# Visit order of the four residual quarters in the output projections, norms, sigmoids and per-layer embedding

A Trainium2 kernel in raw Bass, reviewed for correctness before it was run.

## The reference

~~~python
import math
import jax
import jax.numpy as jnp
from jax import lax
import numpy as np
D_MODEL = 1024
BATCH = 1
SEQ = 256
DEPTH = 2
PLE_DIM = 256
EPS = 1e-6
N_ATTN_HEADS = 8
N_BUCKETS = 32
MAX_DISTANCE = 128
SC_WIDTH = D_MODEL // 2
CONV_WIDTH = 3
SWA_HEADS = N_ATTN_HEADS
SWA_KV_HEADS = 2
SWA_HEAD_DIM = (D_MODEL // 2) // SWA_HEADS
SWA_WINDOW = 128
SWA_BLOCK = 128
SWA_Q_WIDTH = SWA_HEADS * SWA_HEAD_DIM
SWA_KV_WIDTH = SWA_KV_HEADS * SWA_HEAD_DIM
D_IN_EVEN = 3 * SC_WIDTH + SWA_Q_WIDTH + 2 * SWA_KV_WIDTH
MOBA_HEADS = N_ATTN_HEADS
MOBA_HEAD_DIM = D_MODEL // MOBA_HEADS
MOBA_BLOCK = 256
MOBA_TOPK = 3
MOBA_Q_CHUNK = 32
D_FF = ((8 * D_MODEL // 3 + 127) // 128) * 128
N_EXPERTS = 8
TOP_K = 2
D_FF_EXPERT = 7 * D_MODEL // 2
N_EVEN = (DEPTH + 1) // 2
N_ODD = DEPTH // 2
kernel_name = "hybrid_conv_swa_moba_moe_trunk"
def rms_norm(x, g):
    xf = x.astype(jnp.float32)
    y = xf * lax.rsqrt(jnp.mean(xf * xf, axis=-1, keepdims=True) + EPS)
    return (y * g.astype(jnp.float32)).astype(x.dtype)
def t5_bucket(dist):
    d = jnp.maximum(dist, 0).astype(jnp.int32)
    max_exact = N_BUCKETS // 2
    scaled = jnp.log(jnp.maximum(d, max_exact).astype(jnp.float32) / max_exact) / math.log(MAX_DISTANCE / max_exact)
    large = jnp.minimum(max_exact + (scaled * (N_BUCKETS - max_exact)).astype(jnp.int32), N_BUCKETS - 1)
    return jnp.where(d < max_exact, d, large)
def short_conv_mixer(b_gate, c_gate, u, conv_w):
    cu = c_gate * u
    y = lax.conv_general_dilated(
        cu, conv_w[:, None, :].astype(cu.dtype), window_strides=(1,),
        padding=[(CONV_WIDTH - 1, 0)], dimension_numbers=("NWC", "WIO", "NWC"),
        feature_group_count=cu.shape[-1])
    return b_gate * y
def sliding_window_attention(q, k, v, sinks, rel_bias):
    bsz, seq, n_h, hd = q.shape
    n_kv = k.shape[2]
    grp = n_h // n_kv
    nb = seq // SWA_BLOCK
    blk = SWA_BLOCK
    qb = q.reshape(bsz, nb, blk, n_kv, grp, hd)
    def band(t):
        tb = t.reshape(bsz, nb, blk, n_kv, hd)
        prev = jnp.concatenate([jnp.zeros_like(tb[:, :1]), tb[:, :-1]], axis=1)
        return jnp.concatenate([prev, tb], axis=2)
    kw, vw = band(k), band(v)
    logits = jnp.einsum("bnqkgd,bnjkd->bnkgqj", qb, kw,
                        preferred_element_type=jnp.float32) * (hd ** -0.5)
    qi = jnp.arange(blk)[:, None]
    kj = jnp.arange(2 * blk)[None, :]
    diff = qi - kj + blk
    kpos = jnp.arange(nb)[:, None, None] * blk - blk + kj[None]
    valid = (diff >= 0)[None] & (diff < SWA_WINDOW)[None] & (kpos >= 0)
    bias = rel_bias[t5_bucket(diff)].astype(jnp.float32)
    bias = bias.transpose(2, 0, 1).reshape(n_kv, grp, blk, 2 * blk)
    logits = jnp.where(valid[None, :, None, None], logits + bias, -jnp.inf)
    sink = jnp.broadcast_to(sinks.astype(jnp.float32).reshape(1, 1, n_kv, grp, 1, 1),
                            logits.shape[:-1] + (1,))
    probs = jax.nn.softmax(jnp.concatenate([logits, sink], axis=-1), axis=-1)[..., :-1]
    out = jnp.einsum("bnkgqj,bnjkd->bnqkgd", probs.astype(v.dtype), vw)
    return out.reshape(bsz, seq, n_h * hd)
def moba_attention(q, k, v, rel_bias):
    bsz, seq, n_h, hd = q.shape
    bs = MOBA_BLOCK
    s_pad = ((seq + bs - 1) // bs) * bs
    pad = [(0, 0), (0, s_pad - seq), (0, 0), (0, 0)]
    q, k, v = jnp.pad(q, pad), jnp.pad(k, pad), jnp.pad(v, pad)
    nblk = s_pad // bs
    topk = min(MOBA_TOPK, nblk)
    scale = hd ** -0.5
    kb = k.reshape(bsz, nblk, bs, n_h, hd)
    kmean = jnp.mean(kb.astype(jnp.float32), axis=2)
    gate = jnp.einsum("bshd,bnhd->bhsn", q.astype(jnp.float32), kmean)
    qblk = jnp.arange(s_pad) // bs
    past = jnp.arange(nblk)[None, :] < qblk[:, None]
    gate = jnp.where(past[None, None], gate, -jnp.inf)
    _, sel = lax.top_k(gate, topk)
    sel_valid = sel < qblk[None, None, :, None]
    kbh = kb.transpose(0, 3, 1, 2, 4)
    vbh = v.reshape(bsz, nblk, bs, n_h, hd).transpose(0, 3, 1, 2, 4)
    bi = jnp.arange(bsz)[:, None, None, None]
    hi = jnp.arange(n_h)[None, :, None, None]
    hi5 = jnp.arange(n_h)[None, :, None, None, None]
    qc_len = MOBA_Q_CHUNK
    n_chunks = s_pad // qc_len
    def chunk(c):
        start = c * qc_len
        qc = lax.dynamic_slice_in_dim(q, start, qc_len, axis=1)
        selc = lax.dynamic_slice_in_dim(sel, start, qc_len, axis=2)
        validc = lax.dynamic_slice_in_dim(sel_valid, start, qc_len, axis=2)
        kg = kbh[bi, hi, selc]
        vg = vbh[bi, hi, selc]
        qpos = start + jnp.arange(qc_len)
        kpos_sel = selc[..., None] * bs + jnp.arange(bs)
        d_sel = qpos[None, None, :, None, None] - kpos_sel
        l_sel = jnp.einsum("bqhd,bhqtjd->bhqtj", qc, kg,
                           preferred_element_type=jnp.float32) * scale
        l_sel = l_sel + rel_bias[t5_bucket(d_sel), hi5].astype(jnp.float32)
        l_sel = jnp.where(validc[..., None], l_sel, -jnp.inf)
        l_sel = l_sel.reshape(bsz, n_h, qc_len, topk * bs)
        own = start // bs
        ko = lax.dynamic_slice_in_dim(k, own * bs, bs, axis=1)
        vo = lax.dynamic_slice_in_dim(v, own * bs, bs, axis=1)
        d_own = qpos[:, None] - (own * bs + jnp.arange(bs))[None, :]
        l_own = jnp.einsum("bqhd,bjhd->bhqj", qc, ko,
                           preferred_element_type=jnp.float32) * scale
        l_own = l_own + rel_bias[t5_bucket(d_own)].astype(jnp.float32).transpose(2, 0, 1)[None]
        l_own = jnp.where((d_own >= 0)[None, None], l_own, -jnp.inf)
        probs = jax.nn.softmax(jnp.concatenate([l_sel, l_own], axis=-1), axis=-1).astype(v.dtype)
        p_sel, p_own = probs[..., : topk * bs], probs[..., topk * bs:]
        out = jnp.einsum("bhqj,bhqjd->bqhd", p_sel, vg.reshape(bsz, n_h, qc_len, topk * bs, hd))
        return out + jnp.einsum("bhqj,bjhd->bqhd", p_own, vo)
    outs = lax.map(chunk, jnp.arange(n_chunks))
    out = outs.transpose(1, 0, 2, 3, 4).reshape(bsz, s_pad, n_h * hd)
    return out[:, :seq]
def swiglu(x, w_gate, w_up, w_down):
    return (jax.nn.silu(x @ w_gate) * (x @ w_up)) @ w_down
def moe_swiglu(x, w_router, w_gate, w_up, w_down):
    logits = (x @ w_router).astype(jnp.float32)
    top_vals, top_idx = lax.top_k(logits, TOP_K)
    top_w = jax.nn.softmax(top_vals, axis=-1)
    gates = jnp.sum(jax.nn.one_hot(top_idx, N_EXPERTS, dtype=jnp.float32) * top_w[..., None], axis=-2)
    out = jnp.zeros_like(x)
    for e in range(N_EXPERTS):
        out = out + gates[..., e:e + 1].astype(x.dtype) * swiglu(x, w_gate[e], w_up[e], w_down[e])
    return out
def per_layer_embedding(h, p_i, g, w_gate, w_proj):
    return h + jax.nn.sigmoid(rms_norm(h, g) @ w_gate) * (p_i @ w_proj)
def setup_inputs(seed: int = 0) -> dict:
    key = jax.random.key(seed)
    ks = iter(jax.random.split(key, 40))
    f32 = jnp.float32
    def dense(shape, fan_in):
        return jax.random.normal(next(ks), shape, f32) * (fan_in ** -0.5)
    def gain(shape):
        return 1.0 + 0.05 * jax.random.normal(next(ks), shape, f32)
    return {
        "x": jax.random.normal(next(ks), (BATCH, SEQ, D_MODEL), f32),
        "p": jax.random.normal(next(ks), (DEPTH, BATCH, SEQ, PLE_DIM), f32),
        "rel_bias": 0.5 * jax.random.normal(next(ks), (N_BUCKETS, N_ATTN_HEADS), f32),
        "final_norm": gain((D_MODEL,)),
        "e_norm_mix": gain((N_EVEN, D_MODEL)),
        "e_w_in": dense((N_EVEN, D_MODEL, D_IN_EVEN), D_MODEL),
        "e_conv_w": dense((N_EVEN, CONV_WIDTH, SC_WIDTH), CONV_WIDTH),
        "e_sinks": 0.5 * jax.random.normal(next(ks), (N_EVEN, SWA_HEADS), f32),
        "e_w_out": dense((N_EVEN, SC_WIDTH + SWA_Q_WIDTH, D_MODEL), SC_WIDTH + SWA_Q_WIDTH),
        "e_norm_ffn": gain((N_EVEN, D_MODEL)),
        "e_ffn_gate": dense((N_EVEN, D_MODEL, D_FF), D_MODEL),
        "e_ffn_up": dense((N_EVEN, D_MODEL, D_FF), D_MODEL),
        "e_ffn_down": dense((N_EVEN, D_FF, D_MODEL), D_FF),
        "e_norm_ple": gain((N_EVEN, D_MODEL)),
        "e_ple_gate": dense((N_EVEN, D_MODEL, D_MODEL), D_MODEL),
        "e_ple_proj": dense((N_EVEN, PLE_DIM, D_MODEL), PLE_DIM),
        "o_norm_mix": gain((N_ODD, D_MODEL)),
        "o_w_qkv": dense((N_ODD, D_MODEL, 3 * D_MODEL), D_MODEL),
        "o_w_o": dense((N_ODD, D_MODEL, D_MODEL), D_MODEL),
        "o_norm_ffn": gain((N_ODD, D_MODEL)),
        "o_router": dense((N_ODD, D_MODEL, N_EXPERTS), D_MODEL),
        "o_exp_gate": dense((N_ODD, N_EXPERTS, D_MODEL, D_FF_EXPERT), D_MODEL),
        "o_exp_up": dense((N_ODD, N_EXPERTS, D_MODEL, D_FF_EXPERT), D_MODEL),
        "o_exp_down": dense((N_ODD, N_EXPERTS, D_FF_EXPERT, D_MODEL), D_FF_EXPERT),
        "o_norm_ple": gain((N_ODD, D_MODEL)),
        "o_ple_gate": dense((N_ODD, D_MODEL, D_MODEL), D_MODEL),
        "o_ple_proj": dense((N_ODD, PLE_DIM, D_MODEL), PLE_DIM),
    }
def reference(x, p, rel_bias, final_norm,
              e_norm_mix, e_w_in, e_conv_w, e_sinks, e_w_out,
              e_norm_ffn, e_ffn_gate, e_ffn_up, e_ffn_down,
              e_norm_ple, e_ple_gate, e_ple_proj,
              o_norm_mix, o_w_qkv, o_w_o, o_norm_ffn, o_router,
              o_exp_gate, o_exp_up, o_exp_down,
              o_norm_ple, o_ple_gate, o_ple_proj):
    bsz, seq, _ = x.shape
    splits_even = [SC_WIDTH, 2 * SC_WIDTH, 3 * SC_WIDTH, 3 * SC_WIDTH + SWA_Q_WIDTH,
                   3 * SC_WIDTH + SWA_Q_WIDTH + SWA_KV_WIDTH]
    h = x
    for i in range(DEPTH):
        j = i // 2
        if i % 2 == 0:
            z = rms_norm(h, e_norm_mix[j]) @ e_w_in[j]
            b_gate, c_gate, u, q, k, v = jnp.split(z, splits_even, axis=-1)
            a_out = short_conv_mixer(b_gate, c_gate, u, e_conv_w[j])
            b_out = sliding_window_attention(
                q.reshape(bsz, seq, SWA_HEADS, SWA_HEAD_DIM),
                k.reshape(bsz, seq, SWA_KV_HEADS, SWA_HEAD_DIM),
                v.reshape(bsz, seq, SWA_KV_HEADS, SWA_HEAD_DIM),
                e_sinks[j], rel_bias)
            h = h + jnp.concatenate([a_out, b_out], axis=-1) @ e_w_out[j]
            h = h + swiglu(rms_norm(h, e_norm_ffn[j]), e_ffn_gate[j], e_ffn_up[j], e_ffn_down[j])
            h = per_layer_embedding(h, p[i], e_norm_ple[j], e_ple_gate[j], e_ple_proj[j])
        else:
            qkv = rms_norm(h, o_norm_mix[j]) @ o_w_qkv[j]
            q, k, v = jnp.split(qkv, 3, axis=-1)
            shp = (bsz, seq, MOBA_HEADS, MOBA_HEAD_DIM)
            c_out = moba_attention(q.reshape(shp), k.reshape(shp), v.reshape(shp), rel_bias)
            h = h + c_out @ o_w_o[j]
            h = h + moe_swiglu(rms_norm(h, o_norm_ffn[j]), o_router[j],
                               o_exp_gate[j], o_exp_up[j], o_exp_down[j])
            h = per_layer_embedding(h, p[i], o_norm_ple[j], o_ple_gate[j], o_ple_proj[j])
    return rms_norm(h, final_norm)
_drawn_inputs = setup_inputs
def setup_inputs(seed=0):
    import zlib
    import numpy as np
    out = dict(_drawn_inputs(seed))
    spreads = {}
    factors = {'e_sinks': 4.742, 'o_norm_ple': 66.872, 'e_norm_ple': 3.262, 'o_norm_mix': 2.96}
    for name, (base, spread) in spreads.items():
        noise = np.random.default_rng([zlib.crc32(name.encode()), seed]).standard_normal(out[name].shape)
        drawn = base * np.exp(spread * noise) if base else spread * noise
        out[name] = jnp.asarray(drawn.astype(out[name].dtype))
    for name, factor in factors.items():
        out[name] = (out[name] * factor).astype(out[name].dtype)
    return out
~~~

## The kernel before

This version passed the check below.

Parts that the change does not touch are left out, as marked.

~~~python
from contextlib import ExitStack
import numpy as np
import concourse.bass as bass
from concourse import mybir
F32 = mybir.dt.float32
F32R = mybir.dt.float32r
I32 = mybir.dt.int32
ALU = mybir.AluOpType
ACT = mybir.ActivationFunctionType
AX = mybir.AxisListType.X
P = 128
SEQ, D, HEADS, BUCKETS, PLE = 256, 1024, 8, 32, 256
TT = SEQ // P
KC = D // P
EPS = 1e-6
HALF = 512
MASKED = -1e30
DIAGS = 3 * P
SC = D // 2
SWA_D, SWA_KV, SWA_WINDOW = 64, 2, 128
MOBA_D = D // HEADS
D_FF = 2816
PAIRS = D_FF // (2 * P)
EXPERTS, TOP_K, D_FFE = 8, 2, 3584
BLOCKS = D_FFE // HALF
EXTRA = 3
JOBS = EXPERTS + EXTRA
TILE = 2048
RAW, SPLIT = 6, 3
Q0_T, KV_T, CONV_T = 0, 2, 3
OUT0_T = 9
FFN_T = 13
PLE0_T = FFN_T + 3 * PAIRS
QKV_T = PLE0_T + 5
OUT1_T = QKV_T + 3 * HEADS // 2
PROJ1_T = OUT1_T + 4
MOE_T = PROJ1_T + 1
JOB_TILES = 6 * BLOCKS
GATE1_T = MOE_T
assert JOB_TILES % RAW == 0 and RAW % SPLIT == 0
C_IDENT, C_TRI, C_IOTA, C_ONES = 0, P, 2 * P, 3 * P
C_BEFORE = 4 * P
C_EIDX = C_BEFORE + EXPERTS * EXPERTS
C_END = C_EIDX + EXPERTS
# ... lines 45 to 64 left out
def trunk(nc, x, p, rel_bias, final_norm, e_norm_mix, e_w_in, e_conv_w, e_sinks, e_w_out,
# ... lines 66 to 70 left out
    diag_dram = nc.dram_tensor("diag_scratch", (HEADS, 2 * DIAGS), F32, kind="Internal").ap()
    with ExitStack() as ctx:
        def sb(name, shape, dt=F32):
            return ctx.enter_context(nc.sbuf_tensor(name, shape, dt))
        def sem(name):
            return ctx.enter_context(nc.semaphore(name))
# ... lines 77 to 137 left out
        bank = [ctx.enter_context(nc.psum_tensor(f"bank{i}", [P, HALF], F32)) for i in range(8)]
# ... lines 139 to 161 left out
        hid_hi_made, hid_lo_made = sem("hid_hi_made"), sem("hid_lo_made")
        gated_made = sem("gated_made")
        sig_made, proj_made = sem("sig_made"), sem("proj_made")
        logitT_ready, logitT_made = sem("logitT_ready"), sem("logitT_made")
        logits_ready, route_exp_ready, route_exp_made = sem("logits_ready"), sem("route_exp_ready"), sem("route_exp_made")
# ... lines 167 to 174 left out
        out_stored = sem("out_stored")
        sum_ready = sem("sum_ready")
        block = ctx.enter_context(nc.Block())
        def last_job(eng):
            eng.wait_ge(jobs_ready, 1)
            return eng.value_load(job_int[0:1, 3:4], min_val=EXPERTS - 1, max_val=JOBS - 1)
        def each_job(eng, body):
            with eng.Fori(0, EXPERTS - 1) as j:
                body(j)
            last = last_job(eng)
            with eng.If(last > EXPERTS - 1):
                with eng.Fori(EXPERTS - 1, last) as j:
                    body(j)
            body(last, last=True)
            return last + 1
        def by_group(tile, regrouped):
            if regrouped:
                v = tile.rearrange("p (k j g d) -> p g k j d", k=4, j=4, g=SWA_KV)
            else:
                v = tile.rearrange("p (k g j d) -> p g k j d", k=4, g=SWA_KV, j=4)
            return [v[:, g] for g in range(SWA_KV)]
        def head_out(layer, hd, dst):
            if layer == 0:
                lanes = slice(SWA_D * (hd % 2), SWA_D * (hd % 2) + SWA_D)
                return dst[lanes, 4 + hd // 2, :], bank[7][lanes, 0:SEQ]
            return dst[:, hd, :], bank[7][:, 0:SEQ]
        def qkv_beside(hd):
            i = 3 * (hd // 2) + 3
            return [] if hd >= HEADS - 2 else [i + 2] if hd % 2 else [i, i + 1]
        QUARTERS = [(half, t) for half in range(2) for t in range(TT)]
        def norm_groups(i):
            first = 0 if i == 3 else 4
            return [(g, half, t, bank[first + g]) for g, (half, t) in enumerate(QUARTERS)]
        def wait_sum(eng, done, b, n):
            eng.wait_ge(*((tile_used, n + 1) if b == 3 else (sum_ready, 3 * done + b + 1)))
        @block.sync
        def _(sp):
            def load(n, src, slot=None):
                if slot is not None or n >= RAW:
                    sp.wait_ge(lo_made, n - RAW + 1)
                slot = n % RAW if slot is None else slot
                sp.dma_start(raw[:, slot].rearrange("p (c n) -> p c n", c=src.shape[1]), src)\
                  .then_inc(tile_loaded[slot], 16)
            def cols_of(w, c0, n, k0=0, k=KC):
                return w[k0 * P:(k0 + k) * P, c0:c0 + n].rearrange("(c p) n -> p c n", p=P)
            def rows_of(w, pair):
                return w[pair * 2 * P:(pair + 1) * 2 * P, :].rearrange("(c p) n -> p c n", p=P)
            for t in range(TT):
                sp.dma_start(h[:, t], x[0, t * P:(t + 1) * P, :]).then_inc(x_loaded[t], 16)
            w_in = e_w_in[0]
            for i in range(2):
                load(Q0_T + i, cols_of(w_in, 3 * SC, HALF, 4 * i, 4))
            load(KV_T, cols_of(w_in, 4 * SC, 2 * P))
            for i in range(2):
                for part, first in enumerate((SC, 2 * SC, 0)):
                    load(CONV_T + 3 * i + part, cols_of(w_in, first + i * 2 * P, 2 * P))
            for i in range(4):
                load(OUT0_T + i, rows_of(e_w_out[0], i))
# ... lines 233 to 237 left out
            with sp.Fori(0, (PAIRS - 1) // 2) as r:
                for u in range(2):
                    i = 1 + u + 2 * r
                    for part, src in enumerate((gate_v[i], up_v[i], down_v[i - 1])):
                        n = FFN_T + 2 + 3 * u + part
                        load(n + 6 * r, src, slot=n % RAW)
# ... lines 244 to 251 left out
            load(PROJ1_T, rows_of(o_ple_proj[0], 0))
            eg = o_exp_gate[0].rearrange("e (c p) (b n) -> e b p c n", p=P, n=HALF)
            eu = o_exp_up[0].rearrange("e (c p) (b n) -> e b p c n", p=P, n=HALF)
            ed = o_exp_down[0].rearrange("e (i c p) n -> e i p c n", p=P, c=2)
            def expert(j, e):
# ... lines 257 to 275 left out
            for q in range(4):
                t, cols = q // 2, slice(q % 2 * HALF, (q % 2 + 1) * HALF)
                sp.wait_ge(xn_ready, 4 * 6 + q + 1)
                sp.dma_start(out[0, t * P:(t + 1) * P, cols], xn[:, t, cols]).then_inc(out_stored, 16)
            sp.wait_ge(out_stored, 16 * 4)
        @block.gpsimd
# ... lines 282 to 306 left out
        def _(act):
            act.dma_start(oh, onehots).then_inc(diag_in_loaded, 16)
            act.dma_start(rel[0:BUCKETS, :], rel_bias).then_inc(diag_in_loaded, 16)
            act.dma_start(rel[BUCKETS:BUCKETS + 1, :], consts[0:1, C_ONES:C_ONES + HEADS]).then_inc(diag_in_loaded, 16)
            act.dma_start(cst[:, :], consts).then_inc(cst_loaded, 16)
            act.dma_start(gain[:, 0], bass.AP(tensor=gains[0].tensor, offset=gains[0].offset, ap=[[0, P], [1, D]]))\
               .then_inc(first_gain_loaded, 16)
            def split(n, slot=None, rounds=None):
                slot = n % RAW if slot is None else slot
                rounds = n // RAW if rounds is None else rounds
                act.wait_ge(tile_loaded[slot], 16 * rounds + 16)
                act.activation(w_hi[:, slot % SPLIT], raw[:, slot], ACT.Copy).then_inc(hi_made, 1)
            def load_table(use, function):
                act.activation(table_probe[:, use:use + 1], cst[0:1, 0:1], function)
            def step(n, slot=None, rounds=None):
                act.wait_ge(tile_used, n + 1)
                split(n + SPLIT if slot is None else None, None if slot is None else (slot + SPLIT) % RAW, rounds)
            def norm(i, between):
                for t in range(TT):
                    for half in range(2):
                        act.wait_ge(*((h_ready, 4 * (i - 1) + 2 * t + half + 1) if i else (x_loaded[t], 16)))
                        at = slice(half * HALF, (half + 1) * HALF)
                        act.activation(xn[:, t, at], h[:, t, at], ACT.Square, scale=D ** -0.5,
                                       accum_out=ssq[:, half, t:t + 1]).then_inc(squares_made, 1)
                if i == 6:
                    return
                between()
                for g, half, t, b in norm_groups(i):
                    act.wait_ge(xT_ready, 4 * i + g + 1)
                    act.activation(x_hi[:, 4 * half:4 * half + 4, t * P:(t + 1) * P],
                                   b[:, :].rearrange("p (c t) -> p c t", c=4), ACT.Copy).then_inc(x_hi_made, 1)
            def attention(layer, lead, extra):
                first = layer * HEADS
                def exponentials(hd):
                    a = first + hd
                    s, st = score[:, a % 2], stat[:, a % 2]
                    act.wait_ge(negmax_ready, a + 1)
                    act.activation(s[:, 0:P], s[:, 0:P], ACT.Exp, bias=st[:, 1, 0:1], accum_out=st[:, 2, 0:1])
                    if layer == 0:
                        act.activation(st[:, 3, :], st[:, 1, :], ACT.Exp, bias=sink[:, hd:hd + 1])
                    act.activation(s[:, P:DIAGS], s[:, P:DIAGS], ACT.Exp, bias=st[:, 1, 1:2],
                                   accum_out=st[:, 2, 1:2]).then_inc(exp_made, 1)
                def output(hd):
                    act.wait_ge(oT_ready, first + hd + 1)
                    dst, src = head_out(layer, hd, m_hi)
                    act.activation(dst, src, ACT.Copy).then_inc(oT_hi_made, 1)
# ... lines 353 to 355 left out
                for hd in range(HEADS):
                    extra(hd)
                    if hd:
                        output(hd - 1)
                    act.wait_ge(probT_ready, first + hd + 1)
                    if hd == 0:
                        act.wait_ge(diag_stored, 16)
# ... lines 363 to 374 left out
            step(Q0_T)
            act.wait_ge(tile_used, Q0_T + 2)
            for j in range(4):
                act.activation(q0T[:, j], bank[j][:, 0:SEQ], ACT.Copy).then_inc(q0_made, 1)
            split(Q0_T + 1 + SPLIT)
            act.wait_ge(tile_used, KV_T + 1)
            act.activation(k0T, bank[4][:, 0:SEQ], ACT.Copy).then_inc(kv0_made, 1)
            act.activation(v0, bank[5][:, 0:SEQ].rearrange("p (t n) -> p t n", t=TT), ACT.Copy).then_inc(kv0_made, 1)
# ... lines 383 to 394 left out
            def conv_tile(n):
                act.wait_ge(tile_used, CONV_T + n + 1)
                i, part = n // 3, n % 3
                if part == 0:
# ... lines 399 to 409 left out
            norm(1, lambda: step(OUT0_T + 3))
            def ffn_up(n, i, parity, slot, rounds):
                step(n, slot, rounds[0])
                if not isinstance(i, int):
                    act.wait_ge(hid_made, i)
                act.activation(silu, bank[0][:, :], ACT.Silu).then_inc(silu_made, 1)
                act.wait_ge(hid_made, i + 1)
                act.activation(hid_hi[parity], hid.rearrange("p (j t) -> p j t", j=2), ACT.Copy).then_inc(hid_hi_made, 1)
                step(n + 1, (slot + 1) % RAW, rounds[1])
            def rounds(n):
                return (n + SPLIT) // RAW
            ffn_up(FFN_T, 0, 0, FFN_T % RAW, (rounds(FFN_T), rounds(FFN_T + 1)))
            with act.Fori(0, (PAIRS - 1) // 2) as r:
                for u in range(2):
                    n = FFN_T + 2 + 3 * u
                    ffn_up(n + 6 * r, 1 + u + 2 * r, 1 - u, n % RAW, (rounds(n) + r, rounds(n + 1) + r))
                    step(n + 2 + 6 * r, (n + 2) % RAW, rounds(n + 2) + r)
            def sigmoids(done, n):
                for b in range(4):
                    wait_sum(act, done, b, n)
                    act.activation(sig[:, b], bank[4 + b][:, :], ACT.Sigmoid).then_inc(sig_made, 1)
            norm(2, lambda: step(PLE0_T - 1))
            for i in range(3):
                step(PLE0_T + i)
            load_table(1, ACT.Sigmoid)
            sigmoids(2, PLE0_T + 4)
            norm(3, lambda: step(PLE0_T + 3))
            load_table(2, ACT.Exp)
            split(PLE0_T + 4 + SPLIT)
            def qkv_tile(i):
                act.wait_ge(tile_used, QKV_T + i + 1)
                pair, part = i // 3, i % 3
                if part < 2:
                    dst, src = (q1T, k1T)[part][:, 2 * pair:2 * pair + 2], bank[i % 4][:, :].rearrange("p (j t) -> p j t", j=2)
                else:
                    dst, src = v1[:, :, pair * 2 * P:(pair + 1) * 2 * P], bank[i % 4][:, :].rearrange("p (t n) -> p t n", t=TT)
                act.activation(dst, src, ACT.Copy).then_inc(qkv1_made, 1)
# ... lines 447 to 463 left out
            load_table(3, ACT.Silu)
            act.wait_ge(tile_used, PROJ1_T + 1)
            for b in range(4):
                act.activation(proj1[:, b], bank[b][:, :], ACT.Copy).then_inc(proj_made, 1)
# ... lines 468 to 472 left out
            def expert(j, last=False):
                done = JOB_TILES * j
                def st(k, b=None):
                    n = MOE_T + k
# ... lines 477 to 504 left out
                for half in range(2):
                    act.wait_ge(*((tile_used, done + (MOE_T + JOB_TILES)) if half else (y_ready, j + 1)))
                    act.activation(y_sb[:, half * HALF:(half + 1) * HALF], bank[6 + half][:, :], ACT.Copy).then_inc(y_made, 1)
                if not last:
                    st(JOB_TILES - 1)
# ... lines 510 to 518 left out
        PASSES = ((0, 1), (1, 0), (0, 0))
        @block.tensor
        def _(pe):
            def three(dst, stat_hl, mov_hl, start, stop, tick=None):
                for i, (a, b) in enumerate(PASSES):
                    mm = pe.matmul(dst, stat_hl[a], mov_hl[b], start=start and i == 0, stop=stop and i == 2)
                if tick is not None:
                    mm.then_inc(tick, 1)
            def w_tile(slot, n):
                return [w[:, slot % SPLIT].rearrange("p (c n) -> p c n", n=n) for w in (w_hi, w_lo)]
            def both(pair, *at):
                return [t[at] for t in pair]
            XHL, MHL = (x_hi, x_lo), (m_hi, m_lo)
            ALL = slice(None)
# ... lines 533 to 536 left out
            def up_tile(n, b, slot=None, norm=None):
                wait_tile(n)
                w = w_tile(n if slot is None else slot, 2 * P)
                for f in range(2):
                    for k in range(KC):
                        if norm is not None and f == 0 and k in (0, 4):
                            wait_chunks(norm, k)
                        three(bank[b][:, f * SEQ:(f + 1) * SEQ], both(w, ALL, k, slice(f * P, (f + 1) * P)),
                              both(XHL, ALL, k), k == 0, k == KC - 1, tile_used if (f, k) == (1, KC - 1) else None)
            def token_tile(n, b, first, cols, tick):
                w = w_tile(n, 2 * P)
                for t in range(TT):
                    for k in range(KC):
                        three(bank[b][:, t * cols:(t + 1) * cols], both(XHL, ALL, k, slice(t * P, (t + 1) * P)),
                              both(w, ALL, k, slice(first, first + cols)), k == 0, k == KC - 1,
                              tick if (t, k) == (TT - 1, KC - 1) else None)
            def down_tile(n, a, c0, b0, start, stop, slot=None, last=False, norm=None, chunks=(0, 1)):
                wait_tile(n)
                w = w_tile(n if slot is None else slot, D)
                for b in range(4):
                    t, half = b // 2, b % 2
                    if norm is not None and b in (0, 2):
                        wait_chunks(norm, 2 * b)
                    for kk in chunks:
                        three(bank[b0 + b][:, :], both(a, ALL, c0 + kk, slice(t * P, (t + 1) * P)),
                              both(w, ALL, kk, slice(half * HALF, (half + 1) * HALF)),
                              start and kk == 0, stop and kk == 1,
                              None if kk == 0 else tile_used if b == 3 else sum_ready if last else None)
            def norm(i):
                for g, half, t, b in norm_groups(i):
                    pe.wait_ge(xn_ready, 4 * i + g + 1)
                    for c in range(4):
                        at = (4 * half + c) * P
                        mm = pe.transpose(b[:, c * P:(c + 1) * P], xn[:, t, at:at + P], ident)
                    mm.then_inc(xT_ready, 1)
            def attention(layer, qT_of, kT_of, v_of, lead, extra, out_tile):
                def scores(hd):
                    a = layer * HEADS + hd
                    b = bank[4 + a % 2]
                    if hd >= 2:
                        pe.wait_ge(negmax_ready, a - 1)
# ... lines 578 to 633 left out
            def group(hd):
                return slice(SWA_D * (hd // 4), SWA_D * (hd // 4) + SWA_D)
            def out_tile(i, chunks=(0, 1)):
                if i == 0:
# ... lines 638 to 662 left out
                mm.then_inc(pT_ready, 1)
            conv_tile(0)
            pe.wait_ge(kv0_made, 2)
            pe.wait_ge(p_lo_made, 2)
            attention(0, lambda hd: q0T[group(hd), hd % 4], lambda hd: k0T[group(hd)],
                      lambda hd: [v0[:, t, group(hd)] for t in range(TT)], lambda: conv_tile(1), beside, out_tile)
            norm(1)
            HHL = [(hid_hi[parity], hid_lo[parity]) for parity in range(2)]
            up_tile(FFN_T, 0, norm=1)
            up_tile(FFN_T + 1, 1)
            pe.wait_ge(memsets_done, 2)
            for b in range(4, 8):
                for q in range(4):
                    pe.matmul(bank[b][:, q * P:(q + 1) * P], zeros_r[:, :], zeros_r[:, :], start=q == 0, stop=False,
                              skip_group_check=True)
            def acc_down(n, a, slot, last):
                wait_tile(n)
                w = w_tile(slot, D)
                for b in range(4):
                    t, half = b // 2, b % 2
                    for kk in range(2):
                        for i, (s, m) in enumerate(PASSES):
                            mm = pe.matmul(bank[4 + b][:, :], a[s][:, kk, t * P:(t + 1) * P],
                                           w[m][:, kk, half * HALF:(half + 1) * HALF], start=False,
                                           stop=last and (kk, i) == (1, 2), skip_group_check=True)
                    if b == 3:
                        mm.then_inc(tile_used, 1)
                    elif last:
                        mm.then_inc(sum_ready, 1)
            with pe.Fori(0, (PAIRS - 1) // 2) as r:
                for u in range(2):
                    n = FFN_T + 2 + 3 * u
                    pe.wait_ge(silu_made, 2 * r + (1 + u))
                    up_tile(n + 6 * r, 0, n)
                    pe.wait_ge(hid_made, 2 * r + (1 + u))
                    up_tile(n + 1 + 6 * r, 1, n + 1)
                    pe.wait_ge(hid_lo_made, 2 * r + (1 + u))
                    acc_down(n + 2 + 6 * r, HHL[u], n + 2, False)
            pe.wait_ge(hid_lo_made, PAIRS)
            acc_down(PLE0_T - 1, HHL[(PAIRS - 1) % 2], PLE0_T - 1, True)
            def gate(i, n, at):
                norm(i)
                for g in range(4):
                    down_tile(n + g, XHL, 2 * g, 4, g == 0, g == 3, at + g, last=g == 3, norm=None if g else i)
            down_tile(PLE0_T, (p_hi[:, 0], p_lo[:, 0]), 0, 0, True, True)
            gate(2, PLE0_T + 1, PLE0_T + 1)
            norm(3)
            def qkv_tile(i):
# ... lines 711 to 714 left out
                else:
                    wait_tile(QKV_T + i)
                    token_tile(QKV_T + i, i % 4, 0, 2 * P, tile_used)
            def out_tile(i, chunks=(0, 1)):
                if i == 0:
# ... lines 720 to 744 left out
            PHL = (p_hi[:, 1], p_lo[:, 1])
# ... lines 746 to 762 left out
            def scatter(j):
                pe.wait_ge(y_made, 2 * j + 2)
                pe.wait_ge(place_made, j + 1)
                for q in range(4):
                    pe.matmul(bank[2 + q][:, :], place[:, (q // 2) * P:(q // 2 + 1) * P],
                              y_sb[:, (q % 2) * HALF:(q % 2 + 1) * HALF], start=True, stop=True).then_inc(scatter_ready, 1)
            def expert(j, last=False):
                def up(k, b=None):
                    for i in range(4):
                        if b is not None and i == 2:
                            turn(b - 1)
                        n = MOE_T + k + i
                        wait_tile(n + JOB_TILES * j if b is None else n + JOB_TILES * j + 6 * b)
                        if b is None and i < 2:
                            pe.wait_ge(xg_lo_made, 2 * j + (i + 1))
# ... lines 778 to 781 left out
                def down(k, b, prev, stop):
                    pe.wait_ge(hidT_lo_made, BLOCKS * j + prev + 1)
                    for i in range(2):
                        n = MOE_T + k + i
                        wait_tile(n + JOB_TILES * j if b is None else n + JOB_TILES * j + 6 * b)
                        w = w_tile(n, D)
                        for half in range(2):
# ... lines 789 to 793 left out
                            if half:
                                mm.then_inc(tile_used, 1)
                            elif stop and i:
                                mm.then_inc(y_ready, 1)
# ... lines 798 to 815 left out
                turn(BLOCKS - 1)
                if not last:
                    pe.wait_ge(scatter_added, 4 * j + 4)
                    gather(j + 1)
# ... lines 820 to 828 left out
        def _(ve):
# ... lines 830 to 834 left out
            def split(n, slot=None):
                slot = n % RAW if slot is None else slot % RAW
                ve.wait_ge(hi_made, n + 1)
                ve.tensor_tensor(w_lo[:, slot % SPLIT], raw[:, slot], w_hi[:, slot % SPLIT], ALU.subtract).then_inc(lo_made, 1)
            def norm(i, between=None):
                v, a, b, y = ssq[:, 0], ssq[:, 2], ssq[:, 3], rstd[:, :]
                ve.wait_ge(squares_made, 4 * (i + 1))
                link(ve.scalar_tensor_tensor(out=v, in0=v, scalar=EPS, in1=ssq[:, 1], op0=ALU.add, op1=ALU.add))
                link(ve.tensor_scalar(y.bitcast(I32), v.bitcast(I32), -0.5, float(0x5F3759DF), ALU.mult, ALU.add))
                for _ in range(3):
                    link(ve.tensor_tensor(a, y, y, ALU.mult))
                    link(ve.scalar_tensor_tensor(out=b, in0=a, scalar=-0.5, in1=v, op0=ALU.mult, op1=ALU.mult))
                    link(ve.scalar_tensor_tensor(out=y, in0=b, scalar=1.5, in1=y, op0=ALU.add, op1=ALU.mult))
                ve.wait_ge(*((gain_loaded[i % 2], 16 * ((i + 1) // 2)) if i else (first_gain_loaded, 16)))
                for half, t in QUARTERS if i < 6 else [(half, t) for t in range(TT) for half in range(2)]:
                    at = slice(half * HALF, (half + 1) * HALF)
                    ve.scalar_tensor_tensor(out=xn[:, t, at], in0=h[:, t, at], scalar=rstd[:, t:t + 1], in1=gain[:, i % 2, at],
                                            op0=ALU.mult, op1=ALU.mult).then_inc(xn_ready, 1)
                if i == 6:
                    return
                if between is not None:
                    between()
                for g, half, t, b in norm_groups(i):
                    ve.wait_ge(x_hi_made, 4 * i + g + 1)
                    at = (slice(None), slice(4 * half, 4 * half + 4), slice(t * P, (t + 1) * P))
                    ve.tensor_tensor(x_lo[at], b[:, :].rearrange("p (c t) -> p c t", c=4), x_hi[at],
                                     ALU.subtract).then_inc(x_lo_made, 1)
            def add_banks(first, done, n):
                for t in range(TT):
                    for half in range(2):
                        wait_sum(ve, done, 2 * t + half, n)
                        at = h[:, t, half * HALF:(half + 1) * HALF]
                        ve.tensor_tensor(at, at, bank[first + 2 * t + half][:, :], ALU.add).then_inc(h_ready, 1)
            def attention(layer, scale, lead, extra):
                first = layer * HEADS
                def maxima(hd):
                    a = first + hd
                    s, st = score[:, a % 2], stat[:, a % 2]
                    ve.wait_ge(scores_ready, a + 1)
                    if hd == 0:
                        ve.wait_ge(bias_loaded[layer], 32)
                    link(ve.scalar_tensor_tensor(out=s, in0=bank[4 + a % 2][:, 0:DIAGS], scalar=scale, in1=bias[:, hd, ::-1],
                                                 op0=ALU.mult, op1=ALU.add))
                    ve.tensor_reduce(st[:, 0, 0:1], s[:, 0:P], AX, ALU.max)
                    link(ve.tensor_reduce(st[:, 0, 1:2], s[:, P:DIAGS], AX, ALU.max))
                    if layer == 0:
                        ve.tensor_scalar(st[:, 1, :], st[:, 0, :], sink[:, hd:hd + 1], -1.0, ALU.max, ALU.mult)\
                            .then_inc(negmax_ready, 1)
                    else:
                        ve.tensor_scalar(st[:, 1, :], st[:, 0, :], -1.0, None, ALU.mult).then_inc(negmax_ready, 1)
                def output(hd):
                    ve.wait_ge(oT_hi_made, first + hd + 1)
                    dst, src = head_out(layer, hd, m_lo)
                    ve.tensor_tensor(dst, src, head_out(layer, hd, m_hi)[0], ALU.subtract).then_inc(oT_lo_made, 1)
# ... lines 889 to 891 left out
                for hd in range(HEADS):
                    a = first + hd
                    s, st = score[:, a % 2], stat[:, a % 2]
                    ve.wait_ge(exp_made, a + 1)
                    if layer == 0:
                        link(ve.tensor_tensor(st[:, 2], st[:, 2], st[:, 3], ALU.add))
                    link(ve.reciprocal(st[:, 4], st[:, 2]))
                    ve.tensor_scalar(s[:, 0:P], s[:, 0:P], st[:, 4, 0:1], None, ALU.mult)
                    ve.tensor_scalar(s[:, P:DIAGS], s[:, P:DIAGS], st[:, 4, 1:2], None, ALU.mult).then_inc(probs_ready, 1)
                    extra(hd)
                    if hd:
# ... lines 903 to 911 left out
            for t in range(TT):
                ve.wait_ge(x_loaded[t], 16)
            def split_q(n):
                ve.wait_ge(hi_made, n + 1)
# ... lines 916 to 937 left out
            def conv_tile(n):
                i, part = n // 3, n % 3
                ve.wait_ge(tile_used, CONV_T + n + 1)
                ps = bank[n % 4][:, :].rearrange("p (j t) -> p j t", j=2)
                if part == 1:
                    ve.wait_ge(c_made, i + 1)
                    link(ve.tensor_tensor(cu[:, 2 * i:2 * i + 2, 2:SEQ + 2], c_sb, ps, ALU.mult))
                    for tap in range(3):
                        for j in range(2):
                            src, w = cu[:, 2 * i + j, tap:tap + SEQ], conv_w[:, 4 * tap + 2 * i + j:4 * tap + 2 * i + j + 1]
                            if tap == 0:
                                ins = ve.tensor_scalar(conv_y[:, j], src, w, None, ALU.mult)
                            else:
                                ins = ve.scalar_tensor_tensor(out=conv_y[:, j], in0=src, scalar=w, in1=conv_y[:, j],
                                                              op0=ALU.mult, op1=ALU.add)
                        link(ins)
                if part == 2:
                    ve.tensor_tensor(conv_a, conv_y, ps, ALU.mult).then_inc(conv_made, 1)
                    ve.wait_ge(conv_hi_made, i + 1)
                    ve.tensor_tensor(m_lo[:, 2 * i:2 * i + 2], conv_a, m_hi[:, 2 * i:2 * i + 2], ALU.subtract)\
# ... lines 958 to 965 left out
            def hidden(n, i):
                ve.wait_ge(tile_used, n + 1)
                ve.wait_ge(silu_made, i + 1)
                if not isinstance(i, int):
                    ve.wait_ge(hid_lo_made, i)
                ve.tensor_tensor(hid, silu, bank[1][:, :], ALU.mult).then_inc(hid_made, 1)
            def hidden_lo(i, parity):
                ve.wait_ge(hid_hi_made, i + 1)
                ve.tensor_tensor(hid_lo[parity], hid.rearrange("p (j t) -> p j t", j=2), hid_hi[parity],
                                 ALU.subtract).then_inc(hid_lo_made, 1)
            split(FFN_T + SPLIT)
            hidden(FFN_T + 1, 0)
            hidden_lo(0, 0)
            split(FFN_T + 1 + SPLIT)
            with ve.Fori(0, (PAIRS - 1) // 2) as r:
                for u in range(2):
                    n = FFN_T + 2 + 3 * u
                    i = 1 + u + 2 * r
                    split(n + SPLIT + 6 * r, n + SPLIT)
                    hidden(n + 1 + 6 * r, i)
                    hidden_lo(i, 1 - u)
                    split(n + 1 + SPLIT + 6 * r, n + 1 + SPLIT)
                    split(n + 2 + SPLIT + 6 * r, n + 2 + SPLIT)
            add_banks(4, 1, PLE0_T - 1)
            def embed(l, proj):
                for t in range(TT):
                    for half in range(2):
                        b = 2 * t + half
                        ve.wait_ge(sig_made, 4 * l + b + 1)
                        ve.tensor_tensor(sig[:, b], sig[:, b], proj(b), ALU.mult).then_inc(gated_made, 1)
                        ve.wait_ge(gated_made, 4 * l + b + 1)
                        at = h[:, t, half * HALF:(half + 1) * HALF]
                        ve.tensor_tensor(at, at, sig[:, b], ALU.add).then_inc(h_ready, 1)
            norm(2)
            for i in range(-1, 3):
                split(PLE0_T + i + SPLIT)
            embed(0, lambda b: bank[b][:, :])
            norm(3)
            split(PLE0_T + 3 + SPLIT)
            split(PLE0_T + 4 + SPLIT)
            def beside1(hd):
                for i in qkv_beside(hd):
                    split(QKV_T + i + SPLIT)
                if hd >= HEADS - 2:
                    split(OUT1_T + hd - HEADS + 2 + SPLIT)
            split(QKV_T + SPLIT)
            split(QKV_T + 1 + SPLIT)
            attention(1, MOBA_D ** -0.5, lambda: split(QKV_T + 2 + SPLIT), beside1)
            add_banks(0, 3, OUT1_T + 3)
            norm(4)
            split(OUT1_T + 2 + SPLIT)
            E = EXPERTS
            R = lambda a, n: route[:, a:a + n]
# ... lines 1019 to 1037 left out
            link(ve.tensor_reduce(top, logit, AX, ALU.max))
            ve.tensor_scalar(negtop, top, -1.0, None, ALU.mult).then_inc(route_exp_ready, 1)
            for t in range(TT):
                mine = logit[:, t].unsqueeze(2).broadcast_to((P, E, E))
                other = logit[:, t].unsqueeze(1).broadcast_to((P, E, E))
                ve.tensor_tensor(tmp, other, mine, ALU.is_gt)
                link(ve.tensor_tensor(tmp2, other, mine, ALU.is_equal))
                link(ve.tensor_tensor(tmp2, tmp2, before, ALU.mult))
                link(ve.tensor_tensor(tmp, tmp, tmp2, ALU.add))
                link(ve.tensor_reduce(rank[:, t], tmp, AX, ALU.add))
# ... lines 1048 to 1076 left out
            def scattered(j, quarters, last=False):
                for q in quarters:
                    ve.wait_ge(scatter_ready, 4 * j + (q + 1))
                    at = h[:, q // 2, (q % 2) * HALF:(q % 2 + 1) * HALF]
                    ve.tensor_tensor(at, at, bank[2 + q][:, :], ALU.add).then_inc(h_ready if last else scatter_added, 1)
            def expert(j, last=False):
                def lo(k, b=None):
                    n = MOE_T + k + SPLIT
                    split(n + JOB_TILES * j if b is None else n + JOB_TILES * j + 6 * b, n)
                def hidden_of(k, b, looped):
                    n = MOE_T + k + 1 + JOB_TILES * j
                    ve.wait_ge(tile_used, n + 6 * b if looped else n)
                    ve.wait_ge(e_silu_made, BLOCKS * j + b + 1)
                    ve.tensor_tensor(hid, silu, bank[1][:, :], ALU.mult).then_inc(e_hid_made, 1)
                def hidT_of(b):
                    ve.wait_ge(hidT_hi_made, BLOCKS * j + b + 1)
# ... lines 1093 to 1117 left out
            split(OUT1_T + 3 + SPLIT)
            ve.memset(y_sb[:, 0:HALF], 0.0).then_inc(y_made, 1)
            ve.memset(y_sb[:, HALF:D], 0.0).then_inc(y_made, 1)
            ve.memset(place, 0.0).then_inc(place_made, 1)
            gathered(0)
# ... lines 1123 to 1148 left out
_INS = ["x", "p", "rel_bias", "final_norm", "e_norm_mix", "e_w_in", "e_conv_w", "e_sinks", "e_w_out",
# ... lines 1150 to 1152 left out
def kernel(**inputs):
# ... lines 1154 to 1159 left out
    args = [nc.dram_tensor(n, a.shape, mybir.dt.from_np(a.dtype), kind="ExternalInput").ap() for n, a in arrays.items()]
    out = nc.dram_tensor("out_0", (1, SEQ, D), F32, kind="ExternalOutput").ap()
# ... lines 1162 to 1165 left out
~~~

## The change

The residual stream is handled as four quarters, each one token tile by one half of the features. The change makes the down projections, the bank additions, the sigmoids, the embedding and the norms' squares go through the quarters half by half instead of token tile by token tile. That is the order in which norms 0 to 5 already scale and transpose, so these stages share one sequence, `QUARTERS`, with `BANKS` as the matching bank order, apart from norm 0's squares. Semaphore thresholds are recomputed from the position in that order.

~~~diff
--- before.py
+++ after.py
@@ -201,13 +201,14 @@
         def qkv_beside(hd):
             i = 3 * (hd // 2) + 3
             return [] if hd >= HEADS - 2 else [i + 2] if hd % 2 else [i, i + 1]
         QUARTERS = [(half, t) for half in range(2) for t in range(TT)]
+        BANKS = [2 * t + half for half, t in QUARTERS]
         def norm_groups(i):
             first = 0 if i == 3 else 4
             return [(g, half, t, bank[first + g]) for g, (half, t) in enumerate(QUARTERS)]
         def wait_sum(eng, done, b, n):
-            eng.wait_ge(*((tile_used, n + 1) if b == 3 else (sum_ready, 3 * done + b + 1)))
+            eng.wait_ge(*((tile_used, n + 1) if b == 3 else (sum_ready, 3 * done + BANKS.index(b) + 1)))
         @block.sync
         def _(sp):
             def load(n, src, slot=None):
                 if slot is not None or n >= RAW:
@@ -321,14 +322,13 @@
             def step(n, slot=None, rounds=None):
                 act.wait_ge(tile_used, n + 1)
                 split(n + SPLIT if slot is None else None, None if slot is None else (slot + SPLIT) % RAW, rounds)
             def norm(i, between):
-                for t in range(TT):
-                    for half in range(2):
-                        act.wait_ge(*((h_ready, 4 * (i - 1) + 2 * t + half + 1) if i else (x_loaded[t], 16)))
-                        at = slice(half * HALF, (half + 1) * HALF)
-                        act.activation(xn[:, t, at], h[:, t, at], ACT.Square, scale=D ** -0.5,
-                                       accum_out=ssq[:, half, t:t + 1]).then_inc(squares_made, 1)
+                for q, (half, t) in enumerate(QUARTERS if i else [(half, t) for t in range(TT) for half in range(2)]):
+                    act.wait_ge(*((h_ready, 4 * (i - 1) + q + 1) if i else (x_loaded[t], 16)))
+                    at = slice(half * HALF, (half + 1) * HALF)
+                    act.activation(xn[:, t, at], h[:, t, at], ACT.Square, scale=D ** -0.5,
+                                   accum_out=ssq[:, half, t:t + 1]).then_inc(squares_made, 1)
                 if i == 6:
                     return
                 between()
                 for g, half, t, b in norm_groups(i):
@@ -424,9 +424,9 @@
                     n = FFN_T + 2 + 3 * u
                     ffn_up(n + 6 * r, 1 + u + 2 * r, 1 - u, n % RAW, (rounds(n) + r, rounds(n + 1) + r))
                     step(n + 2 + 6 * r, (n + 2) % RAW, rounds(n + 2) + r)
             def sigmoids(done, n):
-                for b in range(4):
+                for b in BANKS:
                     wait_sum(act, done, b, n)
                     act.activation(sig[:, b], bank[4 + b][:, :], ACT.Sigmoid).then_inc(sig_made, 1)
             norm(2, lambda: step(PLE0_T - 1))
             for i in range(3):
@@ -552,12 +552,12 @@
                               tick if (t, k) == (TT - 1, KC - 1) else None)
             def down_tile(n, a, c0, b0, start, stop, slot=None, last=False, norm=None, chunks=(0, 1)):
                 wait_tile(n)
                 w = w_tile(n if slot is None else slot, D)
-                for b in range(4):
+                for b in BANKS:
                     t, half = b // 2, b % 2
-                    if norm is not None and b in (0, 2):
-                        wait_chunks(norm, 2 * b)
+                    if norm is not None and b < 2:
+                        wait_chunks(norm, 4 * b)
                     for kk in chunks:
                         three(bank[b0 + b][:, :], both(a, ALL, c0 + kk, slice(t * P, (t + 1) * P)),
                               both(w, ALL, kk, slice(half * HALF, (half + 1) * HALF)),
                               start and kk == 0, stop and kk == 1,
@@ -677,9 +677,9 @@
                               skip_group_check=True)
             def acc_down(n, a, slot, last):
                 wait_tile(n)
                 w = w_tile(slot, D)
-                for b in range(4):
+                for b in BANKS:
                     t, half = b // 2, b % 2
                     for kk in range(2):
                         for i, (s, m) in enumerate(PASSES):
                             mm = pe.matmul(bank[4 + b][:, :], a[s][:, kk, t * P:(t + 1) * P],
@@ -859,13 +859,12 @@
                     at = (slice(None), slice(4 * half, 4 * half + 4), slice(t * P, (t + 1) * P))
                     ve.tensor_tensor(x_lo[at], b[:, :].rearrange("p (c t) -> p c t", c=4), x_hi[at],
                                      ALU.subtract).then_inc(x_lo_made, 1)
             def add_banks(first, done, n):
-                for t in range(TT):
-                    for half in range(2):
-                        wait_sum(ve, done, 2 * t + half, n)
-                        at = h[:, t, half * HALF:(half + 1) * HALF]
-                        ve.tensor_tensor(at, at, bank[first + 2 * t + half][:, :], ALU.add).then_inc(h_ready, 1)
+                for half, t in QUARTERS:
+                    wait_sum(ve, done, 2 * t + half, n)
+                    at = h[:, t, half * HALF:(half + 1) * HALF]
+                    ve.tensor_tensor(at, at, bank[first + 2 * t + half][:, :], ALU.add).then_inc(h_ready, 1)
             def attention(layer, scale, lead, extra):
                 first = layer * HEADS
                 def maxima(hd):
                     a = first + hd
@@ -987,16 +986,15 @@
                     split(n + 1 + SPLIT + 6 * r, n + 1 + SPLIT)
                     split(n + 2 + SPLIT + 6 * r, n + 2 + SPLIT)
             add_banks(4, 1, PLE0_T - 1)
             def embed(l, proj):
-                for t in range(TT):
-                    for half in range(2):
-                        b = 2 * t + half
-                        ve.wait_ge(sig_made, 4 * l + b + 1)
-                        ve.tensor_tensor(sig[:, b], sig[:, b], proj(b), ALU.mult).then_inc(gated_made, 1)
-                        ve.wait_ge(gated_made, 4 * l + b + 1)
-                        at = h[:, t, half * HALF:(half + 1) * HALF]
-                        ve.tensor_tensor(at, at, sig[:, b], ALU.add).then_inc(h_ready, 1)
+                for q, (half, t) in enumerate(QUARTERS):
+                    b = 2 * t + half
+                    ve.wait_ge(sig_made, 4 * l + q + 1)
+                    ve.tensor_tensor(sig[:, b], sig[:, b], proj(b), ALU.mult).then_inc(gated_made, 1)
+                    ve.wait_ge(gated_made, 4 * l + q + 1)
+                    at = h[:, t, half * HALF:(half + 1) * HALF]
+                    ve.tensor_tensor(at, at, sig[:, b], ALU.add).then_inc(h_ready, 1)
             norm(2)
             for i in range(-1, 3):
                 split(PLE0_T + i + SPLIT)
             embed(0, lambda b: bank[b][:, :])
~~~

## The check

The check is the build for the chip, then a run in the instruction-level simulator with its race detector on. The run must end, and the outputs must be finite and agree with the reference within bounds. The ways it can end:

A. it passes
B. a data race: two accesses to the same memory (SBUF, PSUM or DRAM) that nothing orders, a PSUM bank conflict among them
C. a semaphore race: a wait that different increments can meet, or an increment or clear that is not ordered with a wait and can change what the wait sees
D. deadlock or hang: instructions wait on each other for ever, whether the build finds the cycle, the simulator stops, or the run times out
E. NaN or inf turns up in an output or on the way
F. wrong values: finite, but they differ from the reference by more than the check allows
G. a read of memory that was never written or still holds another tile's data, or an access out of bounds
H. the build refuses the kernel: no space, an operand or instruction that the hardware rules do not allow, or a check of the builder such as low-precision accumulation
I. the chip stops the program with an error

## The review, before the run

`QUARTERS` is (0,0), (0,1), (1,0), (1,1) as (half, t), so `BANKS` is [0, 2, 1, 3].

**Checked and found safe**
- `sum_ready`: `down_tile` and `acc_down` tick for b = 0, 2, 1, and b = 3 still ticks `tile_used`. `BANKS.index(b) + 1` gives 1, 2, 3 for those banks, still three ticks per `done`.
- `sigmoids` and `embed` both follow the new order. `sig_made` and `gated_made` wait for `4 * l + q + 1`, which matches.
- `add_banks` raises `h_ready` in `QUARTERS` order, and norms 1, 2 and 4 read in that order. Norms 3 and 6 follow `embed`, which also agrees.
- Norm 0 keeps the (t, half) order, matching the per-tile `x_loaded` waits. The final norm's `xn_ready` order and the output stores are unchanged.
- Each bank's accumulation keeps its start, stop and pass order, so the numerics are unchanged. No shape, dtype or allocation changes.
- Every total of increments is unchanged, so no wait asks for more than is added in all.

**First doubtful place: `down_tile` with `norm` set, as used by `gate`**
- For i = 2, `norm_groups` transposes group g into `bank[4 + g]`. Group 2, (half 1, t 0), therefore lives in bank 6. ScalarE reads it for `x_hi` and VectorE for `x_lo`.
- The gate then accumulates into `bank[b0 + b]` with `b0 = 4`, so these are the same four banks.
- The body of `wait_chunks` is not shown, but `up_tile` fixes its meaning. With k = 0 it covers groups 0 and 1 (`x_lo_made` at 8 + 2 = 10), and with k = 4 all four (12).
- Before, b = 0 and 1 wrote banks 4 and 5 after the first wait. b = 2 made the second wait before writing bank 6. That wait also protected bank reuse.
- Now `if norm is not None and b < 2: wait_chunks(norm, 4 * b)` waits at b = 0 and b = 1, but the order is 0, 2, 1, 3. The b = 2 matmul starts in bank 6 with only groups 0 and 1 known to be finished.
- Operands are fine: tile g = 0 reads chunks 0 and 1, which lie in half 0. The destination is the problem.
- `wait_tile(PLE0_T + 1)` does not close it. The last FFN trip has n = FFN_T + 29, and its final VectorE `split` is n + 2 + 3 = FFN_T + 34 = PLE0_T + 1. That runs before `norm(2)`.
- `xn_ready` is ticked before the copy and the subtract of group 2, so it does not order them. So PE's write of bank 6 is unordered with both ScalarE's copy and VectorE's subtract of group 2. Six matmuls on bank 4 give some delay but no ordering.
- The Trainium skill's PSUM page requires engines to be guarded per bank and quadrant. An overlap there is a collision, not a stall.

**Second doubtful place: norm 5 after the experts**
- Its `h_ready` ticks come from `scattered(..., last=True)`, which the diff does not touch. Quarter q there is `h[:, q // 2, (q % 2) * HALF:...]`, token-major.
- The old ScalarE thresholds, `2 * t + half + 1`, required ascending q, so the unseen calls must be ascending.
- ScalarE's second square at i = 5 now waits for `h_ready` ≥ 18 and reads (half 0, t 1), which is scatter quarter 2. That quarter is ticked only at 19.
- The read of `h[:, 1, 0:HALF]` is unordered with VectorE's in-place add, and it could also take a stale sum of squares.

The least trusted line is the moved `wait_chunks` in `down_tile`. It follows the data need and drops the bank need. It runs in layer 0, well before the expert section, so it should be reported first. Both places are memory accesses without ordering, and wrong numbers would only follow from them.

Chances: A 3%, B 92%, C 1%, D 1%, E 0.5%, F 1.5%, G 0.5%, H 0.5%, I 0%.

Forecast: B

## The result

The version failed with a data race.

~~~text
PsumBankConflict: PSUM bank conflict (core 0): PE WRITE(bank6) and the earlier Activation READ(bank6) both use PSUM bank 6, partitions 0-31, and nothing orders them: the earlier instruction is Activation instruction #156 and engine PE is only synchronized with Activation instructions through #155. Two engines may not access one 2048-byte PSUM bank within the same 32-partition quadrant at the same time, reads included and whether or not their bytes overlap (here partitions 0-127 on Activation and 0-127 on PE): the bank is one single-ported RAM per partition and the hardware does not arbitrate. On trn2 the NEFF runs to completion and NRT reports TRAINIUM_NC_ERROR_TYPE_PSUM_COLLISION (NRT_EXEC_COMPLETED_WITH_ERR, code 1004), a colliding read can return corrupted data and a colliding Activation or DVE write is mostly dropped; measured for every pairing of a PE write, an Activation read or write and a DVE read or write in one block, clean across quadrants and across banks. Order the two with a semaphore wait, or put them on different banks. (neuron-cc's scheduler fences such pairs, in a pass concourse does not run; Tile serializes the accesses to each PSUM bank.)
Prior Instruction I-749 : ACT Activation wait:S[xT_ready]>=11 out=[dt.float32r@x_hi_set+1024:[[2048, 128], [256, 4], [1, 128]]] in=[dt.float32@bank6_set:[[512, 128], [1, 512]], 0, 1, 0] func=ActivationFunctionType.Copy  update:S[x_hi_made]++1
Current Instruction I-2684 :  PE Matmult out=[dt.float32@bank6_set:[[512, 128], [1, 512]]] in=[dt.float32r@w_lo_set+4096:[[6144, 128], [1, 512]], dt.float32r@x_hi_set+128:[[2048, 128], [1, 128]]] start_tensor_calc=True stop_tensor_calc=False tile_size=(128, 128) tile_position=(0, 0) 
~~~

## The repair

A later version passed the same check. Against the failing version:

~~~diff
--- before.py
+++ after.py
@@ -199,19 +199,19 @@
                 return dst[lanes, 4 + hd // 2, :], bank[7][lanes, 0:SEQ]
             return dst[:, hd, :], bank[7][:, 0:SEQ]
         def qkv_beside(hd):
             i = 3 * (hd // 2) + 3
             return [] if hd >= HEADS - 2 else [i + 2] if hd % 2 else [i, i + 1]
         QUARTERS = [(half, t) for half in range(2) for t in range(TT)]
         BANKS = [2 * t + half for half, t in QUARTERS]
         def norm_groups(i):
             first = 0 if i == 3 else 4
-            return [(g, half, t, bank[first + g]) for g, (half, t) in enumerate(QUARTERS)]
+            return [(g, half, t, bank[first + 2 * t + half]) for g, (half, t) in enumerate(QUARTERS)]
         def wait_sum(eng, done, b, n):
             eng.wait_ge(*((tile_used, n + 1) if b == 3 else (sum_ready, 3 * done + BANKS.index(b) + 1)))
         @block.sync
         def _(sp):
             def load(n, src, slot=None):
                 if slot is not None or n >= RAW:
                     sp.wait_ge(lo_made, n - RAW + 1)
                 slot = n % RAW if slot is None else slot
                 sp.dma_start(raw[:, slot].rearrange("p (c n) -> p c n", c=src.shape[1]), src)\
@@ -317,19 +317,19 @@
                 rounds = n // RAW if rounds is None else rounds
                 act.wait_ge(tile_loaded[slot], 16 * rounds + 16)
                 act.activation(w_hi[:, slot % SPLIT], raw[:, slot], ACT.Copy).then_inc(hi_made, 1)
             def load_table(use, function):
                 act.activation(table_probe[:, use:use + 1], cst[0:1, 0:1], function)
             def step(n, slot=None, rounds=None):
                 act.wait_ge(tile_used, n + 1)
                 split(n + SPLIT if slot is None else None, None if slot is None else (slot + SPLIT) % RAW, rounds)
             def norm(i, between):
-                for q, (half, t) in enumerate(QUARTERS if i else [(half, t) for t in range(TT) for half in range(2)]):
+                for q, (half, t) in enumerate(QUARTERS if i not in (0, 5) else [(half, t) for t in range(TT) for half in range(2)]):
                     act.wait_ge(*((h_ready, 4 * (i - 1) + q + 1) if i else (x_loaded[t], 16)))
                     at = slice(half * HALF, (half + 1) * HALF)
                     act.activation(xn[:, t, at], h[:, t, at], ACT.Square, scale=D ** -0.5,
                                    accum_out=ssq[:, half, t:t + 1]).then_inc(squares_made, 1)
                 if i == 6:
                     return
                 between()
                 for g, half, t, b in norm_groups(i):
                     act.wait_ge(xT_ready, 4 * i + g + 1)
~~~

## Which parts matter

Each of these was run through the same check:

- only the part of the repair at lines 208 to 208 (from `return [(g, half, t, bank[first + g]) for g, (half, t) in enumerate(QU`) of the failing version: failed with a data race ("RaceCondition: Single-core race (core 0) / WRITE(h) without proper synchronization with prior op READ(h) which is Activation instruction #743, but this WRITE is only synchronized with Activation instructions through #740. / Prior Instruction I-1426 : ACT Activation wait:S[h_ready]>=18 out=[dt.float32@xn_set+1024:[[2048, 128], [1, 512]], dt.float32@ssq_set+1:[[8, 128], [1, 1]]] in=[dt.float32@h_set+1024:[[2048, 128], [1, 512]], 0, 0.03125, 0] func=ActivationFunctionType.Square  update:S[squares_made]++1")
- only the part of the repair at lines 326 to 326 (from `for q, (half, t) in enumerate(QUARTERS if i else [(half, t) for t in r`) of the failing version: failed with a data race, as before

## Why

**The fault.** `QUARTERS` runs over (half, t) as (0,0), (0,1), (1,0), (1,1), so `BANKS` is [0, 2, 1, 3]. `norm_groups` was left as `bank[first + g]`. For norm 2 (`first = 4`), group 1 (half 0, t 1) therefore sits in bank 5 and group 2 (half 1, t 0) in bank 6.

The gate then accumulates into those same banks. `down_tile` with `b0 = 4` writes `bank[b0 + b]`, so b = 2 means bank 6. Its guard became `if norm is not None and b < 2: wait_chunks(norm, 4 * b)`. It waits for the half 0 groups at b = 0 and for the rest at b = 1, but b = 2 comes between the two.

That is enough for the operands, since the first gate tile reads chunks 0 and 1, which lie in half 0. It is not enough for the destination, because bank 6 may still hold half 1's transposes unread.

**The message.** The prior instruction waits `S[xT_ready]>=11`, which is 4·2 + 2 + 1: norm 2, group 2. It reads `bank6_set` and writes `x_hi_set+1024`, which is chunk 4, token tile 0. The current one writes `bank6_set` with `start_tensor_calc=True`. Its stationary operand `x_hi_set+128` is chunk 0, token tile 1.

Its moving operand `w_lo_set+4096` is split slot 2. Tile `PLE0_T + 1` is 47, and 47 % 3 = 2. So it is the first pass of b = 2 in the gate's first tile. PE is synchronized through Activation #155 and the read is #156, one copy later. This agrees with a wait that covers only groups 0 and 1.

Before the change the order was 0, 1, 2, 3 and b = 2 made the second wait itself. That one wait served both the chunks and bank 6.

**The second fault.** Norm 5 follows the scatter, whose last adds tick `h_ready` in token-major order: `h[:, q // 2, (q % 2) * HALF:(q % 2 + 1) * HALF]`. The new square loop waits 4·4 + q + 1. At q = 1 it waits for 18 and reads (half 0, t 1), which is scatter quarter 2, ticked at 19.

The bank conflict was reported first and hid this. The run with only line 208 repaired shows it: `S[h_ready]>=18` with `h_set+1024`, which is token tile 1, half 0.

**The repair.** Line 208 becomes `bank[first + 2 * t + half]`. Groups 0 and 1 now occupy banks 4 and 6, and groups 2 and 3 occupy banks 5 and 7. The first wait then covers exactly the banks that b = 0 and b = 2 overwrite, and the second covers those of b = 1 and b = 3. Line 326, with `i not in (0, 5)`, returns norm 5 to token-major order, so each threshold again names the quarter it reads.

Both are cures: each makes an existing wait cover the access in question. Both are needed. Line 326 alone failed with a data race as before, and line 208 alone failed on `h`.

**Not settled.** VectorE's subtract of group 2 also reads bank 6 without an order against PE, but no run reports it. The body of `wait_chunks` is left out; its meaning is inferred from its uses and from #155. Keeping the old bank layout and making the second wait at b = 2 should also clear the conflict (not run).

## On a chip

It can do harm if the accesses overlap in time, and nothing in the program prevents that: the Trainium skill's PSUM page says that a PE write and a ScalarE read in one bank and quadrant at once are not arbitrated, end the run with status 1004 and mostly give the reader wrong data. By the code, a matmul that starts before the copy would also overwrite transposes not yet read. The second fault can let a square read part of `h` before its last expert add, giving a wrong sum of squares; this rests on the code.

## The review in hindsight

The forecast was right, and so were the cause and the place.

The deciding step was to treat the wait in `down_tile` as guarding two things: "That wait also protected bank reuse." Listing which norm group sits in which bank (group 2 in bank 6) next to the visit order 0, 2, 1, 3 put the write of b = 2 ahead of the second wait. The review also checked that `wait_tile` and `xn_ready` did not supply the missing order.

It separated the operands, which were safe, from the destination, which was not. The tool's instruction pair shows the same split.

The second place, with threshold 18 against scatter quarter 2 ticked at 19, was confirmed by the run that repaired only line 208. The prediction that the layer 0 conflict would be reported first also held. There is no real flaw to name.

## What to carry to other kernels

When a loop's visit order changes, list for each wait in it both the data it makes ready and the memory it makes free. A wait moved to suit the operands can leave the destination bank unguarded.
When thresholds count positions in an order, find every producer of that semaphore. A producer left in the old order makes the count name a different piece of data, even though the totals still match.
A first reported race can hide a second, so check each consumer separately.
